# Start-up rework of a fused attention, pooling and MoE kernel: constant loads, query projection order, Sqrt warm-ups and the Pool/other split of expert low parts

A Trainium2 kernel in raw Bass, reviewed for correctness before it was run.

## The reference

~~~python
import math
import jax, jax.numpy as jnp
from jax import lax
import numpy as np
D_MODEL = 1024
BATCH = 1
SEQ = 256
DEPTH = 1
HEAD_DIM = 64
NSA_HEADS = 8
NSA_KV_GROUPS = 2
NSA_Q_PER_GROUP = NSA_HEADS // NSA_KV_GROUPS
NSA_WIDTH = NSA_HEADS * HEAD_DIM
KV_WIDTH = NSA_KV_GROUPS * HEAD_DIM
CMP_BLOCK = 32
CMP_STRIDE = 16
SEL_BLOCK = 64
SEL_TOPN = 8
FORCE_BONUS = 1000.0
WINDOW = 512
Q_BLOCK = 128
SEL_Q_BLOCK = 64
POOL_WINDOWS = (2, 4, 8, 16)
POOL_GROUP = 64
POOL_WIDTH = POOL_GROUP * len(POOL_WINDOWS)
MEM_HEADS = 4
MEM_WIDTH = MEM_HEADS * HEAD_DIM
N_BRANCH = 3
IN_WIDTHS = (NSA_WIDTH, 6 * KV_WIDTH, 3 * NSA_HEADS, POOL_WIDTH, MEM_WIDTH, N_BRANCH * D_MODEL)
IN_WIDTH = NSA_WIDTH + 6 * KV_WIDTH + 3 * NSA_HEADS + POOL_WIDTH + MEM_WIDTH + N_BRANCH * D_MODEL
N_EXPERTS = 32
TOP_K = 4
D_FF = 1024
SWIGLU_LIMIT = 7.0
SWIGLU_ALPHA = 1.702
ROPE_THETA = 10000.0
EPS = 1e-5
NEG_INF = -1e30
TINY = 1e-30
kernel_name = "hybrid_nsa_pool_memxattn_moe"
def rms_norm(x, g):
    xf = x.astype(jnp.float32)
    y = xf * lax.rsqrt(jnp.mean(xf * xf, axis=-1, keepdims=True) + EPS)
    return (y * g.astype(jnp.float32)).astype(x.dtype)
def rope(x, pos):
    half = HEAD_DIM // 2
    inv = ROPE_THETA ** (-jnp.arange(half, dtype=jnp.float32) / half)
    ang = pos.astype(jnp.float32)[:, None] * inv[None, :]
    cos = jnp.cos(ang)[None, :, None, :]
    sin = jnp.sin(ang)[None, :, None, :]
    xf = x.astype(jnp.float32)
    x1, x2 = xf[..., :half], xf[..., half:]
    return jnp.concatenate([x1 * cos - x2 * sin, x2 * cos + x1 * sin], axis=-1).astype(x.dtype)
def masked_softmax(s, mask):
    s = jnp.where(mask, s.astype(jnp.float32), NEG_INF)
    m = jnp.max(s, axis=-1, keepdims=True)
    e = jnp.where(mask, jnp.exp(s - m), 0.0)
    return e / jnp.maximum(jnp.sum(e, axis=-1, keepdims=True), TINY)
def nsa_compressed(q, k, v, cmp_pos, cmp_w1, cmp_w2):
    B, S = q.shape[0], q.shape[1]
    nc = (S - CMP_BLOCK) // CMP_STRIDE + 1
    tok = jnp.arange(nc)[:, None] * CMP_STRIDE + jnp.arange(CMP_BLOCK)[None, :]
    def compress(t, i):
        blk = t[:, tok] + cmp_pos[i][None, None, :, None, :]
        hid = jax.nn.silu(jnp.einsum('bnlgd,lde->bnge', blk, cmp_w1[i]))
        return jnp.einsum('bnge,ef->bngf', hid, cmp_w2[i])
    kc = compress(k, 0)
    vc = compress(v, 1)
    qg = q.reshape(B, S, NSA_KV_GROUPS, NSA_Q_PER_GROUP, HEAD_DIM)
    s = jnp.einsum('bsghd,bngd->bghsn', qg, kc) * (HEAD_DIM ** -0.5)
    t = jnp.arange(S)
    blk_end = jnp.arange(nc) * CMP_STRIDE + CMP_BLOCK - 1
    mask = blk_end[None, :] <= t[:, None]
    p = masked_softmax(s, mask)
    o = jnp.einsum('bghsn,bngd->bsghd', p.astype(vc.dtype), vc)
    return o, jnp.sum(p, axis=2)
def nsa_select_indices(p_grp, S):
    nc = p_grp.shape[-1]
    nsb = S // SEL_BLOCK
    i = jnp.arange(nc)
    j = jnp.arange(nsb)
    overlap = ((i[:, None] * CMP_STRIDE <= j[None, :] * SEL_BLOCK + SEL_BLOCK - 1)
               & (i[:, None] * CMP_STRIDE + CMP_BLOCK - 1 >= j[None, :] * SEL_BLOCK)).astype(jnp.float32)
    score = jnp.einsum('bgsn,nj->bgsj', p_grp, overlap)
    t = jnp.arange(S)
    cur = t // SEL_BLOCK
    valid = j[None, :] * SEL_BLOCK <= t[:, None]
    forced = (j[None, :] == 0) | (j[None, :] == cur[:, None]) | (j[None, :] == cur[:, None] - 1)
    score = jnp.where(valid, score + jnp.where(forced, FORCE_BONUS, 0.0), -1.0)
    _, idx = lax.top_k(score, min(SEL_TOPN, nsb))
    return idx
def nsa_selected(q, k, v, idx):
    B, S = q.shape[0], q.shape[1]
    n = idx.shape[-1]
    nsb = S // SEL_BLOCK
    kb = k.reshape(B, nsb, SEL_BLOCK, NSA_KV_GROUPS, HEAD_DIM).transpose(0, 3, 1, 2, 4)
    vb = v.reshape(B, nsb, SEL_BLOCK, NSA_KV_GROUPS, HEAD_DIM).transpose(0, 3, 1, 2, 4)
    gather = jax.vmap(jax.vmap(lambda tbl, ids: tbl[ids]))
    m_len = n * SEL_BLOCK
    def chunk(c):
        start = c * SEL_Q_BLOCK
        qc = lax.dynamic_slice_in_dim(q, start, SEL_Q_BLOCK, axis=1).reshape(
            B, SEL_Q_BLOCK, NSA_KV_GROUPS, NSA_Q_PER_GROUP, HEAD_DIM)
        ic = lax.dynamic_slice_in_dim(idx, start, SEL_Q_BLOCK, axis=2)
        flat = ic.reshape(B, NSA_KV_GROUPS, SEL_Q_BLOCK * n)
        kg = gather(kb, flat).reshape(B, NSA_KV_GROUPS, SEL_Q_BLOCK, m_len, HEAD_DIM)
        vg = gather(vb, flat).reshape(B, NSA_KV_GROUPS, SEL_Q_BLOCK, m_len, HEAD_DIM)
        kpos = (ic[..., None] * SEL_BLOCK + jnp.arange(SEL_BLOCK)).reshape(B, NSA_KV_GROUPS, SEL_Q_BLOCK, m_len)
        qpos = start + jnp.arange(SEL_Q_BLOCK)
        mask = (kpos <= qpos[:, None])[:, :, None]
        s = jnp.einsum('bqghd,bgqmd->bghqm', qc, kg) * (HEAD_DIM ** -0.5)
        p = masked_softmax(s, mask)
        return jnp.einsum('bghqm,bgqmd->bqghd', p.astype(vg.dtype), vg)
    o = lax.map(chunk, jnp.arange(S // SEL_Q_BLOCK))
    return o.transpose(1, 0, 2, 3, 4, 5).reshape(B, S, NSA_KV_GROUPS, NSA_Q_PER_GROUP, HEAD_DIM)
def nsa_window(q, k, v):
    B, S = q.shape[0], q.shape[1]
    kp = jnp.pad(k, ((0, 0), (WINDOW, 0), (0, 0), (0, 0)))
    vp = jnp.pad(v, ((0, 0), (WINDOW, 0), (0, 0), (0, 0)))
    span = WINDOW + Q_BLOCK
    def chunk(c):
        start = c * Q_BLOCK
        qc = lax.dynamic_slice_in_dim(q, start, Q_BLOCK, axis=1).reshape(
            B, Q_BLOCK, NSA_KV_GROUPS, NSA_Q_PER_GROUP, HEAD_DIM)
        kc = lax.dynamic_slice_in_dim(kp, start, span, axis=1)
        vc = lax.dynamic_slice_in_dim(vp, start, span, axis=1)
        qpos = start + jnp.arange(Q_BLOCK)
        kpos = start - WINDOW + jnp.arange(span)
        diff = qpos[:, None] - kpos[None, :]
        mask = (diff >= 0) & (diff < WINDOW) & (kpos[None, :] >= 0)
        s = jnp.einsum('bqghd,bkgd->bghqk', qc, kc) * (HEAD_DIM ** -0.5)
        p = masked_softmax(s, mask)
        return jnp.einsum('bghqk,bkgd->bqghd', p.astype(vc.dtype), vc)
    o = lax.map(chunk, jnp.arange(S // Q_BLOCK))
    return o.transpose(1, 0, 2, 3, 4, 5).reshape(B, S, NSA_KV_GROUPS, NSA_Q_PER_GROUP, HEAD_DIM)
def pool_mixer(u, w_pool, pool_scale):
    B, S, _ = u.shape
    uf = u.astype(jnp.float32)
    c = jnp.pad(jnp.cumsum(uf, axis=1), ((0, 0), (1, 0), (0, 0)))
    t = jnp.arange(S)
    groups = []
    for gi, w in enumerate(POOL_WINDOWS):
        sl = slice(gi * POOL_GROUP, (gi + 1) * POOL_GROUP)
        lo = jnp.maximum(t + 1 - w, 0)
        cg = c[..., sl]
        cnt = (t + 1 - lo).astype(jnp.float32)
        groups.append((cg[:, t + 1] - cg[:, lo]) / cnt[None, :, None] - uf[..., sl])
    z = jnp.stack(groups, axis=2)
    z = jnp.einsum('bsgc,gce->bsge', z, w_pool.astype(jnp.float32)).reshape(B, S, POOL_WIDTH)
    return (z * pool_scale.astype(jnp.float32)).astype(u.dtype)
def memory_xattn(q, mem_n, w_mem_kv):
    B, S, _ = q.shape
    M = mem_n.shape[1]
    kv = (mem_n @ w_mem_kv).reshape(B, M, 2, MEM_HEADS, HEAD_DIM)
    qh = q.reshape(B, S, MEM_HEADS, HEAD_DIM)
    s = jnp.einsum('bshd,bmhd->bhsm', qh, kv[:, :, 0]) * (HEAD_DIM ** -0.5)
    p = jax.nn.softmax(s.astype(jnp.float32), axis=-1)
    o = jnp.einsum('bhsm,bmhd->bshd', p.astype(kv.dtype), kv[:, :, 1])
    return o.reshape(B, S, MEM_WIDTH)
def clamped_swiglu(gu):
    gate, up = gu[..., :D_FF], gu[..., D_FF:]
    gate = jnp.minimum(gate, SWIGLU_LIMIT)
    up = jnp.clip(up, -SWIGLU_LIMIT, SWIGLU_LIMIT)
    return (up + 1.0) * (gate * jax.nn.sigmoid(SWIGLU_ALPHA * gate))
def moe_ffn(h, w_router, b_router, w_gate_up, b_gate_up, w_down, b_down):
    B, S, D = h.shape
    hf = h.reshape(B * S, D)
    logits = (hf @ w_router + b_router).astype(jnp.float32)
    top_val, top_idx = lax.top_k(logits, TOP_K)
    weights = jax.nn.softmax(top_val, axis=-1)
    combine = jnp.sum(jax.nn.one_hot(top_idx, N_EXPERTS, dtype=jnp.float32) * weights[..., None], axis=1)
    out = jnp.zeros_like(hf)
    for e in range(N_EXPERTS):
        y = clamped_swiglu(hf @ w_gate_up[e] + b_gate_up[e]) @ w_down[e] + b_down[e]
        out = out + combine[:, e:e + 1].astype(hf.dtype) * y
    return out.reshape(B, S, D)
def setup_inputs(seed: int = 0) -> dict:
    key = jax.random.key(seed)
    ks = jax.random.split(key, 24)
    f32 = jnp.float32
    def nrm(k, shape, scale):
        return jax.random.normal(k, shape, f32) * scale
    L = DEPTH
    return {
        "x": nrm(ks[0], (BATCH, SEQ, D_MODEL), 1.0),
        "mem": nrm(ks[1], (BATCH, 256, D_MODEL), 1.0),
        "norm_mix": 1.0 + nrm(ks[2], (L, D_MODEL), 0.02),
        "norm_mem": 1.0 + nrm(ks[3], (L, D_MODEL), 0.02),
        "w_in": nrm(ks[4], (L, D_MODEL, IN_WIDTH), D_MODEL ** -0.5),
        "cmp_pos": nrm(ks[5], (L, 2, CMP_BLOCK, HEAD_DIM), 0.1),
        "cmp_w1": nrm(ks[6], (L, 2, CMP_BLOCK, HEAD_DIM, HEAD_DIM), (CMP_BLOCK * HEAD_DIM) ** -0.5),
        "cmp_w2": nrm(ks[7], (L, 2, HEAD_DIM, HEAD_DIM), HEAD_DIM ** -0.5),
        "w_pool": nrm(ks[8], (L, len(POOL_WINDOWS), POOL_GROUP, POOL_GROUP), POOL_GROUP ** -0.5),
        "pool_scale": 1.0 + nrm(ks[9], (L, POOL_WIDTH), 0.02),
        "w_mem_kv": nrm(ks[10], (L, D_MODEL, 2 * MEM_WIDTH), D_MODEL ** -0.5),
        "w_up_nsa": nrm(ks[11], (L, NSA_WIDTH, D_MODEL), NSA_WIDTH ** -0.5),
        "w_up_pool": nrm(ks[12], (L, POOL_WIDTH, D_MODEL), POOL_WIDTH ** -0.5),
        "w_up_mem": nrm(ks[13], (L, MEM_WIDTH, D_MODEL), MEM_WIDTH ** -0.5),
        "w_out": nrm(ks[14], (L, D_MODEL, D_MODEL), D_MODEL ** -0.5),
        "norm_ffn": 1.0 + nrm(ks[15], (L, D_MODEL), 0.02),
        "w_router": nrm(ks[16], (L, D_MODEL, N_EXPERTS), D_MODEL ** -0.5),
        "b_router": nrm(ks[17], (L, N_EXPERTS), 0.01),
        "w_gate_up": nrm(ks[18], (L, N_EXPERTS, D_MODEL, 2 * D_FF), D_MODEL ** -0.5),
        "b_gate_up": nrm(ks[19], (L, N_EXPERTS, 2 * D_FF), 0.01),
        "w_down": nrm(ks[20], (L, N_EXPERTS, D_FF, D_MODEL), D_FF ** -0.5),
        "b_down": nrm(ks[21], (L, N_EXPERTS, D_MODEL), 0.01),
        "norm_final": 1.0 + nrm(ks[22], (D_MODEL,), 0.02),
    }
def reference(x, mem, norm_mix, norm_mem, w_in, cmp_pos, cmp_w1, cmp_w2, w_pool, pool_scale,
              w_mem_kv, w_up_nsa, w_up_pool, w_up_mem, w_out, norm_ffn, w_router, b_router,
              w_gate_up, b_gate_up, w_down, b_down, norm_final):
    B, S, D = x.shape
    pos = jnp.arange(S)
    split_points = []
    acc = 0
    for w in IN_WIDTHS[:-1]:
        acc += w
        split_points.append(acc)
    for l in range(DEPTH):
        h = rms_norm(x, norm_mix[l])
        proj = h @ w_in[l]
        q, kv, nsa_gate, pool_in, q_mem, merge_gate = jnp.split(proj, split_points, axis=-1)
        q = q.reshape(B, S, NSA_HEADS, HEAD_DIM)
        kv = kv.reshape(B, S, 6, NSA_KV_GROUPS, HEAD_DIM)
        k_cmp, v_cmp = kv[:, :, 0], kv[:, :, 1]
        k_sel, v_sel = rope(kv[:, :, 2], pos), kv[:, :, 3]
        k_win, v_win = rope(kv[:, :, 4], pos), kv[:, :, 5]
        q_rot = rope(q, pos)
        o_cmp, p_grp = nsa_compressed(q, k_cmp, v_cmp, cmp_pos[l], cmp_w1[l], cmp_w2[l])
        sel_idx = nsa_select_indices(p_grp, S)
        o_sel = nsa_selected(q_rot, k_sel, v_sel, sel_idx)
        o_win = nsa_window(q_rot, k_win, v_win)
        g = jax.nn.sigmoid(nsa_gate.astype(jnp.float32)).astype(x.dtype).reshape(
            B, S, NSA_KV_GROUPS, NSA_Q_PER_GROUP, 3)
        o_nsa = (g[..., 0:1] * o_cmp + g[..., 1:2] * o_sel + g[..., 2:3] * o_win).reshape(B, S, NSA_WIDTH)
        o_pool = pool_mixer(pool_in, w_pool[l], pool_scale[l])
        o_mem = memory_xattn(q_mem, rms_norm(mem, norm_mem[l]), w_mem_kv[l])
        mg = jax.nn.sigmoid(merge_gate.astype(jnp.float32)).astype(x.dtype).reshape(B, S, N_BRANCH, D)
        merged = (mg[:, :, 0] * (o_nsa @ w_up_nsa[l])
                  + mg[:, :, 1] * (o_pool @ w_up_pool[l])
                  + mg[:, :, 2] * (o_mem @ w_up_mem[l]))
        x = x + merged @ w_out[l]
        x = x + moe_ffn(rms_norm(x, norm_ffn[l]), w_router[l], b_router[l],
                        w_gate_up[l], b_gate_up[l], w_down[l], b_down[l])
    return rms_norm(x, norm_final)
_drawn_inputs = setup_inputs
def setup_inputs(seed=0):
    import zlib
    import numpy as np
    out = dict(_drawn_inputs(seed))
    spreads = {}
    factors = {'norm_mem': 6.997,
     'b_gate_up': 28.413,
     'b_down': 32.602,
     'norm_final': 7.99,
     'cmp_pos': 8.0,
     'pool_scale': 8.0,
     'norm_ffn': 3.609,
     'b_router': 7.311}
    for name, (base, spread) in spreads.items():
        noise = np.random.default_rng([zlib.crc32(name.encode()), seed]).standard_normal(out[name].shape)
        drawn = base * np.exp(spread * noise) if base else spread * noise
        out[name] = __import__('jax').numpy.asarray(drawn.astype(out[name].dtype))
    for name, factor in factors.items():
        out[name] = (out[name] * factor).astype(out[name].dtype)
    return out
~~~

## The kernel before

This version passed the check below.

Parts that the change does not touch are left out, as marked.

~~~python
from contextlib import ExitStack
import numpy as np
import concourse.bass as bass
from concourse import mybir
F32 = mybir.dt.float32
F32R = mybir.dt.float32r
BF16 = mybir.dt.bfloat16
I32 = mybir.dt.int32
U32 = mybir.dt.uint32
ALU = mybir.AluOpType
ACT = mybir.ActivationFunctionType
AX = mybir.AxisListType.X
P = 128
D = 1024
T = 256
KD = D // P
NT = T // P
HD = 64
HEADS = 8
GROUPS = 2
MEM_HEADS = 4
SCALE = HD ** -0.5
CMP_BLOCK, CMP_STRIDE = 32, 16
HALF = CMP_BLOCK // 2
NC = (T - CMP_BLOCK) // CMP_STRIDE + 1
CP = 32
POOL_WINDOWS = (2, 4, 8, 16)
PAD = 16
EPS = 1e-5
NEG = -1e30
TINY = 1e-30
LIMIT, ALPHA = 7.0, 1.702
NE = 32
FF = 1024
TOPK = 4
SLOTS = 64
ROUNDS = T // SLOTS
NCOL = ROUNDS * NE
Q0, KV0, NG0, PO0, QM0, MG0 = 0, 512, 1280, 1304, 1560, 1816
NGATE = 3 * HEADS
CONSTS = {}
# ... lines 42 to 49 left out
NCONST = _lay_out()
NF = CONSTS["b_ident"][0]
def constants():
# ... lines 53 to 74 left out
    put("slot", np.tile(np.arange(P) % SLOTS, (P, 1)))
    put("iota", np.tile(np.arange(NE), (P, 1)))
# ... lines 77 to 79 left out
    put("b_cmp", np.where(seen, 0.0, NEG))
    put("b_causal", np.where(p[None, :] <= p[:, None], 0.0, NEG))
    put("b_before", p[:, None] < p[None, :])
    put("b_ones", np.ones((P, P)))
    put("b_expert", (p[:, None] % NE == np.arange(NE)[None, :]) & (p[:, None] < 3 * NE))
    return c
UNITS = [("nsa", h, v) for h in range(HEADS) for v in range(2)] + [("mem", h, 0) for h in range(MEM_HEADS)]
NU = len(UNITS)
NMG = 24
def fillers(u):
    return range(NMG * u // NU, NMG * (u + 1) // NU)
CHUNKS = [(w, kh) for w in ("q", "kv1", "kv2", "pq", "memkv") for kh in range(2)]
CHUNKS += [(f"mg{j}", kh) for j in range(6) for kh in range(2)]
CHUNKS += [("upn", 0), ("uppm", 0), ("upn", 1), ("uppm", 1)]
CHUNKS += [("out", i) for i in range(4)]
RAW = 6
EXPERT_CHUNKS = 12
SPLIT = 4
POOL_LO = (2, 6, 10)
def lo_step(i):
    mine = [c for c in range(EXPERT_CHUNKS) if (c in POOL_LO) == (i in POOL_LO)]
    return i in POOL_LO, mine.index(i), len(mine)
RING = (0, 1, RAW, RAW + 1, 2, 3, 4, 5)
assert len(CHUNKS) % RAW == 0 and 2 * EXPERT_CHUNKS % len(RING) == 0 and EXPERT_CHUNKS % SPLIT == 0
def job_order():
    jobs, turn = [], [0]
    def work(*names):
        for n in names:
            jobs.append((n, 2 + turn[0] % 6))
            turn[0] += 1
    work("vec", "xT0", "xT1", "xT2", "xT3", "qA", "qB", "kcv", "ksw", "vsw", "mT0", "mT1", "mT2", "mT3",
         "ng", "swA", "swB", "swk", "pool", "qm", "hid", "km", "kcvc", "vm", "zp",
         "cs00", "cs01", "cs10", "cs11", "S0", "S1", "ct")
    for u in range(NU):
        if u + 2 < NU:
            work(f"S{u + 2}")
        work(f"T{u}")
        work(*[f"mg{j}" for j in fillers(u)])
        if u >= 1 and first_of_pair(u - 1):
            pair = pair_of(u - 1)
            jobs.append((f"o{pair}", pair % 2))
    work(*[f"up{b}{q}" for q in range(4) for b in range(3)])
    jobs.extend((f"acc{b}", b) for b in range(4))
    turn[0] = 0
    for n in ("hT00", "hT01", "hT10", "hT11", "lg0", "lg1", "cs", "cnt", "cbT"):
        jobs.append((n, 4 + turn[0] % 4))
        turn[0] += 1
    return jobs
def pair_of(u):
    kind, h, _ = UNITS[u]
# ... lines 130 to 140 left out
LAST_USE = {"q": "qB", "kv1": "vsw", "kv2": "ng", "pq": "qm", "memkv": "vm"}
# ... lines 142 to 156 left out
JOBS, BANK_USES = job_table()
def build(nc, ins, out):
    with ExitStack() as ctx:
        sb = lambda name, shape, dt=F32: ctx.enter_context(nc.sbuf_tensor(name, shape, dt))
        sem = lambda name: ctx.enter_context(nc.semaphore(name))
        raw = sb("raw", [P, RAW, 4, 512])
        cst = sb("cst", [P, NF])
        cb = sb("cb", [P, NCONST - NF], BF16)
        hpart = sb("hpart", [P, 3, NT, D], BF16)
        cbT = sb("cbT", [NE, T])
        bdn = sb("bdn", [NE, D])
        bparts = sb("bparts", [96, 2 * FF], BF16)
        pos = sb("pos", [P, NT, NCOL])
        wgt = sb("wgt", [P, NT, NCOL])
        rounds = sb("rounds", [1, 1], I32)
        comb = sb("comb", [P, NT, NE])
        rtm = sb("rtm", [P, NT, NE])
        cntb = sb("cntb", [1, 8])
        stat = sb("stat", [P, 16])
        def const(name):
            lo, hi = CONSTS[name]
            return cb[:, lo - NF:hi - NF] if lo >= NF else cst[:, lo:hi]
        with ExitStack() as early:
            se = lambda name, shape, dt=F32: early.enter_context(nc.sbuf_tensor(name, shape, dt))
            sigw = se("sigw", [P, 24 * T])
            cstage = se("cstage", [P, NCONST - NF])
            prow = se("prow", [HALF, 2, P])
            vcol = se("vcol", [P, 96])
            w2 = se("w2", [HD, 2, HD])
            kswap = se("kswap", [P, 2, T])
            wpbd = se("wpbd", [P, 2, P])
            qraw = se("qraw", [P, 4, T])
            qrot = se("qrot", [P, 4, T])
            kcv = se("kcv", [P, 2, T])
            kraw = se("kraw", [P, 2, T])
            krot = se("krot", [P, 2, T])
            vnat = se("vnat", [P, NT, 2, P])
# ... lines 194 to 257 left out
        ps = ctx.enter_context(nc.psum_tensor("ps", [P, 8, 512], F32))
# ... lines 259 to 292 left out
        def taken(eng, name):
            bank, use = JOBS[name]
            eng.wait_ge(free[bank], use + 1)
        def full_of(name):
            return full[JOBS[name][0]]
        def free_of(name):
# ... lines 299 to 304 left out
        landed_before = counts + [0] * (len(RING) - RAW)
        def arrived(eng, w, i):
            c = chunk_at[(w, i)]
            eng.wait_ge(landed[c % RAW], arrived_at[(w, i)])
            return raw[:, c % RAW]
        w_in = ins["w_in"][0].rearrange("(k p) n -> p k n", p=P)
        w_memkv = ins["w_mem_kv"][0].rearrange("(k p) n -> p k n", p=P)
        w_upn = ins["w_up_nsa"][0].rearrange("(k p) n -> p k n", p=P)
        w_upp = ins["w_up_pool"][0].rearrange("(k p) n -> p k n", p=P)
        w_upm = ins["w_up_mem"][0].rearrange("(k p) n -> p k n", p=P)
        w_o = ins["w_out"][0].rearrange("(k p) n -> p k n", p=P)
        w_gu = ins["w_gate_up"][0].rearrange("e (k p) n -> e p k n", p=P)
        w_dn = ins["w_down"][0].rearrange("e (k p) n -> e p k n", p=P)
        x_d = ins["x"][0].rearrange("(t p) d -> p t d", p=P)
        mem_d = ins["mem"][0].rearrange("(t p) d -> p t d", p=P)
        out_d = out[0].rearrange("(t p) d -> p t d", p=P)
        def expert_chunk(e, i):
# ... lines 322 to 331 left out
            return s, raw[:, s] if s < RAW else raw2[:, s - RAW]
        def chunk_landed(eng, n, par, i):
            j = EXPERT_CHUNKS * par + i
            s = RING[j % len(RING)]
            per_expert = 16 * EXPERT_CHUNKS // len(RING)
            eng.wait_ge(landed[s], n * per_expert + (landed_before[s] + 16 * (j // len(RING) + 1) - par * per_expert))
        def split(eng, n, i):
            by_pool, at, per_expert = lo_step(i)
            eng.wait_ge(e_lo[by_pool], n * per_expert + (at + 1))
        def y_out(t):
            return raw[:, t, 0:2, :].rearrange("p a b -> p (a b)")
        block = ctx.enter_context(nc.Block())
        @block.sync
        def _(sp):
            sources = {"kv1": (KV0, 512), "kv2": (KV0 + 512, NG0 + NGATE - KV0 - 512), "pq": (PO0, 512)}
            sources.update({f"mg{j}": (MG0 + 512 * j, 512) for j in range(6)})
            for t in range(NT):
                sp.dma_start(x_sb[:, t, :], x_d[:, t, :]).then_inc(s_x[t], 16)
            for c, (w, i) in enumerate(CHUNKS):
                s = c % RAW
                if (w, i) == ("kv1", 0):
                    sp.dma_start(mem_sb[:, :, :], mem_d).then_inc(s_mem, 16)
                if c >= RAW:
                    computed(sp, last_use(*CHUNKS[c - RAW]))
                if w in sources:
                    c0, n = sources[w]
                    sp.dma_start(raw[:, s, :, 0:n], w_in[:, 4 * i:4 * i + 4, c0:c0 + n]).then_inc(landed[s], 16)
                elif w == "q":
                    for k in range(4):
                        for g in range(GROUPS):
                            dst = raw[:, s, k].rearrange("p (h g d) -> p h g d", h=4, g=GROUPS)[:, :, g]
                            c0 = Q0 + 4 * HD * g
                            src = w_in[:, 4 * i + k, c0:c0 + 4 * HD].rearrange("p (h d) -> p h d", h=4)
                            sp.dma_start(dst, src).then_inc(landed[s], 16)
                elif w == "memkv":
                    sp.dma_start(raw[:, s], w_memkv[:, 4 * i:4 * i + 4, :]).then_inc(landed[s], 16)
                elif w == "upn":
                    sp.dma_start(raw[:, s], w_upn[:, :, 512 * i:512 * i + 512]).then_inc(landed[s], 16)
                elif w == "uppm":
                    sp.dma_start(raw[:, s, 0:2], w_upp[:, :, 512 * i:512 * i + 512]).then_inc(landed[s], 16)
                    sp.dma_start(raw[:, s, 2:4], w_upm[:, :, 512 * i:512 * i + 512]).then_inc(landed[s], 16)
                else:
                    k, col = 4 * (i % 2), 512 * (i // 2)
                    sp.dma_start(raw[:, s], w_o[:, k:k + 4, col:col + 512]).then_inc(landed[s], 16)
            def load(n, par, i):
                s, dst = ring_slot(par, i)
                sp.dma_start(dst, expert_chunk(n if isinstance(n, int) else n % NE, i)).then_inc(landed[s], 16)
            def load_expert(n, par):
                for i in range(EXPERT_CHUNKS):
                    if i < len(RING):
                        by_pool, at, per_expert = lo_step(i - len(RING) + EXPERT_CHUNKS)
                        sp.wait_ge(e_lo[by_pool], n * per_expert + (at + 1 - per_expert))
                    else:
                        split(sp, n, i - len(RING))
                    load(n, par, i)
            for i in range(EXPERT_CHUNKS):
# ... lines 388 to 392 left out
                else:
                    sp.wait_ge(s_mrg, 4)
                load(0, 0, i)
            sp.wait_ge(s_rounds, 1)
            more_rounds = sp.value_load(rounds[0:1, 0:1], min_val=0, max_val=ROUNDS - 1)
            with sp.Fori(0, more_rounds * (NE // 2) + (NE // 2 - 1)) as i:
# ... lines 399 to 401 left out
            for t in range(NT):
                sp.wait_ge(s_fin, t + 1)
                sp.dma_start(out_d[:, t, :], y_out(t)).then_inc(s_out, 16)
            sp.wait_ge(s_out, 16 * NT)
        @block.tensor
        def _(pe):
            ident = const("ident")
            b_ident = const("b_ident")
            def project(name, parts):
                o = start(pe, name)
                for j, (w, lhs) in enumerate(parts):
                    for k in range(KD):
                        m = pe.matmul(o[:, j * T:(j + 1) * T], lhs(arrived(pe, w, k // 4), k % 4), xT[:, k, :],
                                      start=(k == 0), stop=(k == KD - 1), skip_group_check=True)
                m.then_inc(full_of(name), 1)
            pe.wait_ge(s_const, 16)
            pe.wait_ge(s_vec, 16 * 4)
            o = start(pe, "vec")
            pe.transpose(o[:, 0:18], vrow[:, :], ident[0:18, 0:18])
            for i in range(2):
                m = pe.transpose(o[:, 32 + HALF * i:32 + HALF * (i + 1)], prow[:, i], ident[0:HALF, 0:HALF])
            m.then_inc(full_of("vec"), 1)
            def transposes(prefix, src, ready, count):
                pe.wait_ge(ready, count)
                for j in range(4):
                    o = start(pe, f"{prefix}{j}")
                    for kk in range(2):
                        for t in range(NT):
                            k = 2 * j + kk
                            m = pe.transpose(o[:, kk * T + t * P:kk * T + t * P + P], src[:, t, k * P:(k + 1) * P], ident)
                    m.then_inc(full_of(f"{prefix}{j}"), 1)
            transposes("xT", xn, s_xn, 2)
            for j in range(4):
                taken(pe, f"xT{j}")
            cols = lambda c: (lambda w, k: w[:, k, c:c + P])
            project("qA", [("q", cols(0)), ("q", cols(P))])
            project("qB", [("q", cols(2 * P)), ("q", cols(3 * P))])
            project("kcv", [("kv1", cols(0)), ("kv1", cols(P))])
            project("ksw", [("kv1", cols(2 * P)), ("kv2", cols(0))])
            o = start(pe, "vsw")
            for t in range(NT):
                for v, (w, c) in enumerate((("kv1", 3 * P), ("kv2", P))):
                    for k in range(KD):
                        m = pe.matmul(o[:, (2 * t + v) * P:(2 * t + v + 1) * P], xT[:, k, t * P:(t + 1) * P],
                                      arrived(pe, w, k // 4)[:, k % 4, c:c + P],
                                      start=(k == 0), stop=(k == KD - 1), skip_group_check=True)
            m.then_inc(full_of("vsw"), 1)
            transposes("mT", mem_sb, s_xn, 4)
            o = start(pe, "ng")
            for t in range(NT):
                for k in range(KD):
                    m = pe.matmul(o[:, t * NGATE:(t + 1) * NGATE], xT[:, k, t * P:(t + 1) * P],
                                  arrived(pe, "kv2", k // 4)[:, k % 4, 2 * P:2 * P + NGATE],
                                  start=(k == 0), stop=(k == KD - 1), skip_group_check=True)
            m.then_inc(full_of("ng"), 1)
            for name, src, job in (("swA", qraw[:, 0:2], "qA"), ("swB", qraw[:, 2:4], "qB"), ("swk", kraw[:, :], "ksw")):
                taken(pe, job)
                o = start(pe, name)
                m = pe.matmul(o[:, :], const("swap"), src.rearrange("p a t -> p (a t)"), start=True, stop=True)
                m.then_inc(full_of(name), 1)
            project("pool", [("pq", cols(0)), ("pq", cols(P))])
            project("qm", [("pq", cols(2 * P)), ("pq", cols(3 * P))])
            o = start(pe, "hid")
            pe.wait_ge(s_cmp, 16 * 5)
            for i in range(2):
                pe.wait_ge(s_blk, 2 * i + 2)
                for l in range(HALF):
                    m = pe.matmul(o[0:HD, GROUPS * NC * i:GROUPS * NC * (i + 1)], w1[:, i, l, :],
                                  blk[:, i, l].rearrange("p g n -> p (g n)"),
                                  start=(l == 0), stop=(l == HALF - 1), skip_group_check=True)
            m.then_inc(full_of("hid"), 1)
            for j in range(4):
                taken(pe, f"mT{j}")
            o = start(pe, "km")
            for j in range(2):
                for k in range(KD):
                    m = pe.matmul(o[:, j * T:(j + 1) * T], arrived(pe, "memkv", k // 4)[:, k % 4, j * P:(j + 1) * P],
                                  memT[:, k, :], start=(k == 0), stop=(k == KD - 1), skip_group_check=True)
            m.then_inc(full_of("km"), 1)
            pe.wait_ge(s_hid, 1)
            o = start(pe, "kcvc")
# ... lines 483 to 485 left out
            for g in range(GROUPS):
                m = pe.matmul(o[:, P + HD * g:P + HD * (g + 1)], hrep[:, g].rearrange("p a n -> p (a n)"), w2[:, 1, :],
                              start=True, stop=True, skip_group_check=True)
            m.then_inc(full_of("kcvc"), 1)
            o = start(pe, "vm")
            for t in range(NT):
                for k in range(KD):
                    m = pe.matmul(o[:, t * T:(t + 1) * T], memT[:, k, t * P:(t + 1) * P],
                                  arrived(pe, "memkv", k // 4)[:, k % 4, T:2 * T],
                                  start=(k == 0), stop=(k == KD - 1), skip_group_check=True)
            m.then_inc(full_of("vm"), 1)
            pe.wait_ge(s_z, 1)
            pe.wait_ge(s_pw, 16 * 4)
            pe.wait_ge(s_zeros, 1)
            o = start(pe, "zp")
            for j in range(2):
                m = pe.matmul(o[:, j * T:(j + 1) * T], wpbd[:, j, :], zt[:, j, :], start=True, stop=True,
                              skip_group_check=True)
            m.then_inc(full_of("zp"), 1)
            taken(pe, "kcvc")
            pe.wait_ge(s_cb, 1)
            for t in range(NT):
                for g in range(GROUPS):
# ... lines 509 to 511 left out
                    for h in range(4):
                        pe.matmul(o[:, 16 * h:16 * h + NC], qraw[rows, h, t * P:(t + 1) * P], kc[rows, 0:NC],
                                  start=True, stop=False, skip_group_check=True)
                        m = pe.matmul(o[:, 16 * h:16 * h + NC], b_ident, const("b_cmp")[:, t * NC:(t + 1) * NC],
                                      start=False, stop=True, skip_group_check=True)
                    m.then_inc(full_of(name), 1)
            def scores(u):
                kind, h, v = UNITS[u]
# ... lines 520 to 528 left out
                else:
# ... lines 530 to 533 left out
                    for t in range(NT):
# ... lines 535 to 537 left out
                        m = pe.matmul(o[:, at + t * P:at + n], b_ident, const("b_causal"),
                                      start=False, stop=True, skip_group_check=True)
                m.then_inc(full_of(f"S{u}"), 1)
            def turn(u):
                pe.wait_ge(s_pr, u + 1)
                kind = UNITS[u][0]
                o = start(pe, f"T{u}")
                for src, dst in transposed(kind):
                    m = pe.transpose(o[:, dst:dst + P], pbuf[:, u % 3, src:src + P], ident)
                m.then_inc(full_of(f"T{u}"), 1)
            def values(u):
                kind, h, v = UNITS[u]
# ... lines 550 to 578 left out
                if last:
                    m.then_inc(full_of(name), 1)
            scores(0)
            scores(1)
            pe.wait_ge(s_cp, 1)
            o = start(pe, "ct")
            for g in range(GROUPS):
                for t in range(NT):
                    m = pe.transpose(o[:, (2 * g + t) * P:(2 * g + t + 1) * P],
                                     pc[:, t, 4 * g:4 * g + 4, :].rearrange("p h n -> p (h n)"), ident)
            m.then_inc(full_of("ct"), 1)
            for u in range(NU):
                if u + 2 < NU:
# ... lines 592 to 598 left out
            for q in range(4):
                for b, (w, k0, nk, src) in enumerate((("upn", 0, 4, onsa), ("uppm", 0, 2, opool), ("uppm", 2, 2, omem))):
# ... lines 601 to 606 left out
                    for j in range(2):
                        c = (2 * (q % 2) + j) * P
                        for k in range(nk):
                            m = pe.matmul(o[:, j * T:(j + 1) * T], wt[:, k0 + k, c:c + P], src[:, k, :],
                                          start=(k == 0), stop=(k == nk - 1), skip_group_check=True)
                    m.then_inc(full_of(name), 1)
            pe.wait_ge(s_mrg, 4)
            def turn_h2(t):
                pe.wait_ge(s_h2, t + 1)
                for j in range(2):
                    o = start(pe, f"hT{t}{j}")
                    for kk in range(4):
                        k = 4 * j + kk
                        m = pe.transpose(o[:, kk * P:(kk + 1) * P], h2[:, t, k * P:(k + 1) * P], ident)
                    m.then_inc(full_of(f"hT{t}{j}"), 1)
            for t in range(NT):
                for half in range(2):
# ... lines 624 to 629 left out
                    for k in range(KD):
                        m = pe.matmul(o[:, :], merged[:, k, t * P:(t + 1) * P], arrived(pe, "out", 2 * half + k // 4)[:, k % 4, :],
                                      start=False, stop=(k == KD - 1), skip_group_check=True)
                    m.then_inc(full_of(name), 1)
            pe.wait_ge(s_rt, 32)
            for t in range(NT):
# ... lines 636 to 643 left out
                m = pe.matmul(o[:, 0:NE], ones1[0:1, :], brt[0:1, :], start=False, stop=True, skip_group_check=True)
                m.then_inc(full_of(f"lg{t}"), 1)
            pe.wait_ge(s_sel, 1)
            o = start(pe, "cs")
            pe.matmul(o[:, 0:NE], const("b_before"), selb[:, 0, :], start=True, stop=True, skip_group_check=True)
            pe.matmul(o[:, NE:2 * NE], const("b_ones"), selb[:, 0, :], start=True, stop=False, skip_group_check=True)
            m = pe.matmul(o[:, NE:2 * NE], const("b_before"), selb[:, 1, :], start=False, stop=True, skip_group_check=True)
            m.then_inc(full_of("cs"), 1)
            o = start(pe, "cnt")
            for t in range(NT):
                m = pe.matmul(o[:, 0:NE], const("b_ones"), selb[:, t, :], start=(t == 0), stop=(t == 1),
                              skip_group_check=True)
            m.then_inc(full_of("cnt"), 1)
            o = start(pe, "cbT")
            for t in range(NT):
                m = pe.matmul(o[0:NE, t * P:(t + 1) * P], comb[:, t, :], ident, start=True, stop=True,
                              skip_group_check=True)
            m.then_inc(full_of("cbT"), 1)
            pe.sem_inc(s_over, 1)
            def gather(n, xbank):
# ... lines 664 to 690 left out
            def expert(n, par, last):
                X, Y = ((4, 5), (6, 7)) if par == 0 else ((6, 7), (4, 5))
# ... lines 693 to 740 left out
            gather(0, 5)
            pe.wait_ge(s_init, 3)
            pe.wait_ge(s_rounds, 1)
            more_rounds = pe.value_load(rounds[0:1, 0:1], min_val=0, max_val=ROUNDS - 1)
            with pe.Fori(0, more_rounds * (NE // 2) + (NE // 2 - 1)) as i:
                expert(i * 2, 0, False)
                expert(i * 2 + 1, 1, False)
            taken(pe, "cbT")
            pe.wait_ge(s_bdn, 16)
            for b in range(4):
                pe.matmul(ps[:, b, :], cbT[:, (b // 2) * P:(b // 2 + 1) * P], bdn[:, 512 * (b % 2):512 * (b % 2) + 512],
                          start=False, stop=True, skip_group_check=True)
            expert(more_rounds * NE + (NE - 2), 0, False)
            expert(more_rounds * NE + (NE - 1), 1, True)
            for t in range(NT):
                scatter(more_rounds * NE + NE, 1, t)
        @block.scalar
        def _(act):
            act.dma_start(cst[:, :], ins["consts"][:, 0:NF]).then_inc(s_const, 16)
            act.dma_start(vrow[0:8, :], ins["norm_mix"][0].rearrange("(k p) -> k p", p=P)).then_inc(s_vec, 16)
            act.dma_start(vrow[8:16, :], ins["norm_mem"][0].rearrange("(k p) -> k p", p=P)).then_inc(s_vec, 16)
            act.dma_start(vrow[16:18, :], ins["pool_scale"][0].rearrange("(k p) -> k p", p=P)).then_inc(s_vec, 16)
            act.dma_start(prow[:, :, :], ins["cmp_pos"][0].rearrange("i (l a) d -> l i (a d)", a=2)).then_inc(s_vec, 16)
            def sumsq(src, junk, t, count):
                act.activation(junk, src, ACT.Square, accum_out=stat[:, t:t + 1]).then_inc(s_ss, 1)
                act.wait_ge(s_ss, count)
            def deviation(count, lo, cols=(0, NT)):
                act.wait_ge(s_var, count)
                a = stat[:, lo + 2 + cols[0]:lo + 2 + cols[1]]
                act.activation(a, a, ACT.Sqrt).then_inc(s_sd, 1)
            def take(name, dst, o=None, **kw):
                o = computed(act, name) if o is None else o
                act.activation(dst, o, kw.pop("func", ACT.Copy), **kw).then_inc(free_of(name), 1)
            for t in range(NT):
                act.wait_ge(s_x[t], 16)
                sumsq(x_sb[:, t, :], xn[:, t, :], t, t + 1)
            deviation(1, 0)
            o = computed(act, "vec")
            act.activation(vcol[:, 0:18], o[:, 0:18], ACT.Copy)
            take("vec", vcol[:, 32:32 + CMP_BLOCK], o[:, 32:32 + CMP_BLOCK])
            act.wait_ge(s_mem, 16)
            for t in range(NT):
                sumsq(mem_sb[:, t, :], bufM[:, t * D:(t + 1) * D], 4 + t, t + 3)
            deviation(2, 4)
            take("qA", qraw[:, 0:2].rearrange("p a t -> p (a t)"))
            take("qB", qraw[:, 2:4].rearrange("p a t -> p (a t)"))
            o = computed(act, "kcv")
            act.activation(kcv[:, :].rearrange("p a t -> p (a t)"), o, ACT.Copy)
            act.activation(kswap[HD:P].rearrange("p a t -> p (a t)"), o[0:HD], ACT.Copy)
            take("kcv", kswap[0:HD].rearrange("p a t -> p (a t)"), o[HD:P])
            take("ksw", kraw[:, :].rearrange("p a t -> p (a t)"))
            take("vsw", vnat[:, :].rearrange("p t v d -> p (t v d)"))
# ... lines 793 to 808 left out
            def unit_exp(u):
                act.wait_ge(s_nm, u + 1)
                o = ps[:, JOBS[f"S{u}"][0], :]
                for t, (a, b) in enumerate(spans(UNITS[u][0])):
                    m = act.activation(pbuf[:, u % 3, a:b], o[:, a:b], ACT.Exp, bias=us[:, u % 3, 2 + t:3 + t],
                                       scale=SCALE, accum_out=us[:, u % 3, 4 + t:5 + t])
# ... lines 815 to 868 left out
            for signal in (e_yc, e_st):
                act.sem_inc(signal, 1)
            act.dma_start(gfin[:, :], ins["norm_final"].partition_broadcast(P)).then_inc(s_gf, 16)
            def tokens_hi(n, par, bank):
                act.wait_ge(e_ga, n + 1)
                act.activation(xe[:, par, :, 0:SLOTS], ps[:, bank, :].rearrange("p (k s) -> p k s", s=SLOTS),
                               ACT.Copy).then_inc(e_gah, 1)
            def expert(n, par, last):
                X, Y = ((4, 5), (6, 7)) if par == 0 else ((6, 7), (4, 5))
# ... lines 878 to 912 left out
                sigmoid(1)
                low_rows(3)
                ahead(7)
                ahead(8)
                act_hi(1, Y[0])
                ahead(9)
                ahead(10)
                act.wait_ge(e_mul, n * EXPERT_CHUNKS + EXPERT_CHUNKS)
                act.activation(y_sb[:, :], ps[:, X[0]:X[0] + 2, :].rearrange("p b n -> p (b n)"), ACT.Copy).then_inc(e_yc, 1)
                ahead(11)
            tokens_hi(0, 0, 5)
            act.wait_ge(s_rounds, 1)
            more_rounds = act.value_load(rounds[0:1, 0:1], min_val=0, max_val=ROUNDS - 1)
            with act.Fori(0, more_rounds * (NE // 2) + (NE // 2 - 1)) as i:
                expert(i * 2, 0, False)
                expert(i * 2 + 1, 1, False)
            expert(more_rounds * NE + (NE - 2), 0, False)
            expert(more_rounds * NE + (NE - 1), 1, True)
            act.activation(stat[:, 4:5], stat[:, 0:1], ACT.Sqrt)
            for t in range(NT):
                act.wait_ge(e_sc, more_rounds * (2 * NE) + (2 * NE + 1 + t))
                sumsq(ps[:, 2 * t:2 * t + 2, :].rearrange("p b n -> p (b n)"), y_out(NT + t), 12 + t, t + 7)
                deviation(5 + t, 12, (t, t + 1))
        @block.vector
        def _(dve):
            n_link = [0]
            def link(m):
                n_link[0] += 1
                m.then_inc(s_dve, 1)
                dve.wait_ge(s_dve, n_link[0])
            def variance(lo, squares, count, cols=(0, NT)):
                sums, var = stat[:, lo + cols[0]:lo + cols[1]], stat[:, lo + 2 + cols[0]:lo + 2 + cols[1]]
                dve.wait_ge(s_ss, squares)
                dve.tensor_scalar(var, sums, 1.0 / D, EPS, ALU.mult, ALU.add).then_inc(s_var, 1)
                dve.wait_ge(s_sd, count)
                link(dve.reciprocal(sums, var))
            def sigmoid_of_exp(a):
                link(dve.tensor_scalar(a, a, 1.0, None, ALU.add))
                link(dve.reciprocal(a, a))
            dve.memset(ones1[:, :], 1.0).then_inc(s_zero, 1)
            dve.memset(pc[:, :, :, :], 0.0).then_inc(s_zero, 1)
            link(dve.memset(hrep[:, :, :, :], 0.0))
            variance(0, 2, 1)
            for t in range(NT):
                dve.tensor_scalar(xn[:, t, :], x_sb[:, t, :], stat[:, t:t + 1], None, ALU.mult).then_inc(s_xn, 1)
            taken(dve, "vec")
            def scaled(name, dst, col):
                o = computed(dve, name)
                dve.tensor_tensor(dst, o[:, :].rearrange("p (k t) -> p k t", t=T),
                                  vcol[:, col:col + 2].unsqueeze(2).to_broadcast([P, 2, T]), ALU.mult).then_inc(free_of(name), 1)
            for j in range(4):
                scaled(f"xT{j}", xT[:, 2 * j:2 * j + 2, :], 2 * j)
            variance(4, 4, 2)
            for t in range(NT):
                dve.tensor_scalar(mem_sb[:, t, :], mem_sb[:, t, :], stat[:, 4 + t:5 + t], None, ALU.mult).then_inc(s_xn, 1)
            dve.wait_ge(s_cst2, 16)
            dve.tensor_copy(cb[:, :], cstage[:, :]).then_inc(s_cb, 1)
            for j in range(4):
                scaled(f"mT{j}", memT[:, 2 * j:2 * j + 2, :], 8 + 2 * j)
            taken(dve, "ng")
            sigmoid_of_exp(gates[:, :, :].rearrange("p t n -> p (t n)"))
            dve.wait_ge(s_const, 16)
            for name, job, src, dst in (("swA", "qA", qraw[:, 0:2], qrot[:, 0:2]), ("swB", "qB", qraw[:, 2:4], qrot[:, 2:4]),
                                        ("swk", "ksw", kraw[:, :], krot[:, :])):
                o = computed(dve, name)
# ... lines 978 to 1113 left out
            def expert(n, par, last):
                X, Y = ((4, 5), (6, 7)) if par == 0 else ((6, 7), (4, 5))
# ... lines 1116 to 1183 left out
            more_rounds = dve.value_load(rounds[0:1, 0:1], min_val=0, max_val=ROUNDS - 1)
            with dve.Fori(0, more_rounds * (NE // 2) + (NE // 2 - 1)) as i:
                expert(i * 2, 0, False)
                expert(i * 2 + 1, 1, False)
            expert(more_rounds * NE + (NE - 2), 0, False)
            expert(more_rounds * NE + (NE - 1), 1, True)
            dve.wait_ge(s_gf, 16)
            for t in range(NT):
                variance(12, 7 + t, 5 + t, (t, t + 1))
                dve.scalar_tensor_tensor(y_out(t), ps[:, 2 * t:2 * t + 2, :].rearrange("p b n -> p (b n)"), stat[:, 12 + t:13 + t],
                                         gfin[:, :], ALU.mult, ALU.mult).then_inc(s_fin, 1)
        @block.gpsimd
        def _(pool):
            n_link = [0]
            def link(m):
                n_link[0] += 1
                m.then_inc(s_pool, 1)
                pool.wait_ge(s_pool, n_link[0])
            pool.dma_start(cstage[:, :], ins["consts"][:, NF:NCONST]).then_inc(s_cst2, 16)
            link(pool.memset(wpbd[0:HD, :, HD:P], 0.0))
            link(pool.memset(wpbd[HD:P, :, 0:HD], 0.0))
            for b in pb:
                link(pool.memset(b[:, :, 0:PAD], 0.0))
            pool.sem_inc(s_zeros, 1)
            arrived(pool, "q", 1)
            for g in range(GROUPS):
                rows = slice(HD * g, HD * g + HD)
                for i in range(2):
                    src = ins["cmp_w1"][0, i].rearrange("(l a) d e -> a d l e", a=2)[g]
                    pool.dma_start(w1[rows, i], src).then_inc(s_cmp, 16)
                for j in range(2):
                    pool.dma_start(wpbd[rows, j, rows], ins["w_pool"][0, 2 * j + g]).then_inc(s_pw, 16)
            pool.dma_start(w2[:, :, :], ins["cmp_w2"][0].rearrange("i e f -> e i f")).then_inc(s_cmp, 16)
            pool.dma_start(wrt[:, :, :], ins["w_router"][0].rearrange("(k p) e -> p k e", p=P)).then_inc(s_rt, 16)
            pool.dma_start(brt[:, :], ins["b_router"]).then_inc(s_rt, 16)
            taken(pool, "vec")
            taken(pool, "kcv")
            for i in range(2):
                for odd in range(2):
                    rows = slice(HD * odd, HD * (odd + 1))
                    for g in range(GROUPS):
                        src = kcv if g == odd else kswap
                        tok = src[rows, i, :].rearrange("p (n l a) -> p a l n", a=2, l=CMP_STRIDE // 2)[:, odd]
                        for half in range(2):
# ... lines 1228 to 1243 left out
            pinv = const("pinv").rearrange("p (j t) -> p j t", j=2)
            pool.wait_ge(s_const, 16)
            for j in range(2):
                for rows, src in ((lo, b), (hi, c)):
# ... lines 1248 to 1251 left out
            for i in range(3):
                pool.dma_start(bsrc[NE * i:NE * (i + 1), :], ins["b_gate_up"][0]).then_inc(s_bias, 16)
            pool.dma_start(gffn, ins["norm_ffn"][0].partition_broadcast(P)).then_inc(s_gffn, 16)
            pool.dma_start(bdn[:, :], ins["b_down"][0]).then_inc(s_bdn, 16)
            pool.wait_ge(s_bias, 48)
            for i in range(3):
# ... lines 1258 to 1298 left out
_INS = ["x", "mem", "norm_mix", "norm_mem", "w_in", "cmp_pos", "cmp_w1", "cmp_w2", "w_pool", "pool_scale", "w_mem_kv",
        "w_up_nsa", "w_up_pool", "w_up_mem", "w_out", "norm_ffn", "w_router", "b_router", "w_gate_up", "b_gate_up",
        "w_down", "b_down", "norm_final"]
def kernel(**inputs):
# ... lines 1303 to 1307 left out
    ins = {n[3:]: nc.dram_tensor(n, a.shape, mybir.dt.from_np(a.dtype), kind="ExternalInput").ap()
           for n, a in arrays.items()}
    out = nc.dram_tensor("out", (1, T, D), F32, kind="ExternalOutput").ap()
# ... lines 1311 to 1314 left out
~~~

## The change

The change shortens the time before TensorE has useful work and rebalances the expert phase. The fp32 constants now load from the sync queue behind `x`, and the staged constants load after the first weight chunks. The query projection works through each half of the contraction as it lands, for both `qA` and `qB`, rather than waiting for the second half inside the first tile. A dummy Sqrt on a zeroed `stat` column brings in the activation table early, and Pool takes four of the twelve low-part steps per expert instead of three.

~~~diff
--- before.py
+++ after.py
@@ -94,9 +94,9 @@
 CHUNKS += [("out", i) for i in range(4)]
 RAW = 6
 EXPERT_CHUNKS = 12
 SPLIT = 4
-POOL_LO = (2, 6, 10)
+POOL_LO = (2, 5, 8, 10)
 def lo_step(i):
     mine = [c for c in range(EXPERT_CHUNKS) if (c in POOL_LO) == (i in POOL_LO)]
     return i in POOL_LO, mine.index(i), len(mine)
 RING = (0, 1, RAW, RAW + 1, 2, 3, 4, 5)
@@ -171,9 +171,9 @@
         rounds = sb("rounds", [1, 1], I32)
         comb = sb("comb", [P, NT, NE])
         rtm = sb("rtm", [P, NT, NE])
         cntb = sb("cntb", [1, 8])
-        stat = sb("stat", [P, 16])
+        stat = sb("stat", [P, 24])
         def const(name):
             lo, hi = CONSTS[name]
             return cb[:, lo - NF:hi - NF] if lo >= NF else cst[:, lo:hi]
         with ExitStack() as early:
@@ -346,8 +346,9 @@
             sources = {"kv1": (KV0, 512), "kv2": (KV0 + 512, NG0 + NGATE - KV0 - 512), "pq": (PO0, 512)}
             sources.update({f"mg{j}": (MG0 + 512 * j, 512) for j in range(6)})
             for t in range(NT):
                 sp.dma_start(x_sb[:, t, :], x_d[:, t, :]).then_inc(s_x[t], 16)
+            sp.dma_start(cst[:, :], ins["consts"][:, 0:NF]).then_inc(s_const, 16)
             for c, (w, i) in enumerate(CHUNKS):
                 s = c % RAW
                 if (w, i) == ("kv1", 0):
                     sp.dma_start(mem_sb[:, :, :], mem_d).then_inc(s_mem, 16)
@@ -433,10 +434,18 @@
             transposes("xT", xn, s_xn, 2)
             for j in range(4):
                 taken(pe, f"xT{j}")
             cols = lambda c: (lambda w, k: w[:, k, c:c + P])
-            project("qA", [("q", cols(0)), ("q", cols(P))])
-            project("qB", [("q", cols(2 * P)), ("q", cols(3 * P))])
+            jobs = {"qA": start(pe, "qA"), "qB": start(pe, "qB")}
+            for kh in range(2):
+                w = arrived(pe, "q", kh)
+                for n, (name, o) in enumerate(jobs.items()):
+                    for j in range(2):
+                        for k in range(4 * kh, 4 * kh + 4):
+                            m = pe.matmul(o[:, j * T:(j + 1) * T], cols((2 * n + j) * P)(w, k % 4), xT[:, k, :],
+                                          start=(k == 0), stop=(k == KD - 1), skip_group_check=True)
+                    if kh:
+                        m.then_inc(full_of(name), 1)
             project("kcv", [("kv1", cols(0)), ("kv1", cols(P))])
             project("ksw", [("kv1", cols(2 * P)), ("kv2", cols(0))])
             o = start(pe, "vsw")
             for t in range(NT):
@@ -755,9 +764,8 @@
             for t in range(NT):
                 scatter(more_rounds * NE + NE, 1, t)
         @block.scalar
         def _(act):
-            act.dma_start(cst[:, :], ins["consts"][:, 0:NF]).then_inc(s_const, 16)
             act.dma_start(vrow[0:8, :], ins["norm_mix"][0].rearrange("(k p) -> k p", p=P)).then_inc(s_vec, 16)
             act.dma_start(vrow[8:16, :], ins["norm_mem"][0].rearrange("(k p) -> k p", p=P)).then_inc(s_vec, 16)
             act.dma_start(vrow[16:18, :], ins["pool_scale"][0].rearrange("(k p) -> k p", p=P)).then_inc(s_vec, 16)
             act.dma_start(prow[:, :, :], ins["cmp_pos"][0].rearrange("i (l a) d -> l i (a d)", a=2)).then_inc(s_vec, 16)
@@ -770,8 +778,10 @@
                 act.activation(a, a, ACT.Sqrt).then_inc(s_sd, 1)
             def take(name, dst, o=None, **kw):
                 o = computed(act, name) if o is None else o
                 act.activation(dst, o, kw.pop("func", ACT.Copy), **kw).then_inc(free_of(name), 1)
+            act.wait_ge(s_zero, 1)
+            act.activation(stat[:, 17:18], stat[:, 16:17], ACT.Sqrt)
             for t in range(NT):
                 act.wait_ge(s_x[t], 16)
                 sumsq(x_sb[:, t, :], xn[:, t, :], t, t + 1)
             deviation(1, 0)
@@ -927,9 +937,9 @@
                 expert(i * 2, 0, False)
                 expert(i * 2 + 1, 1, False)
             expert(more_rounds * NE + (NE - 2), 0, False)
             expert(more_rounds * NE + (NE - 1), 1, True)
-            act.activation(stat[:, 4:5], stat[:, 0:1], ACT.Sqrt)
+            act.activation(stat[:, 18:19], stat[:, 16:17], ACT.Sqrt)
             for t in range(NT):
                 act.wait_ge(e_sc, more_rounds * (2 * NE) + (2 * NE + 1 + t))
                 sumsq(ps[:, 2 * t:2 * t + 2, :].rearrange("p b n -> p (b n)"), y_out(NT + t), 12 + t, t + 7)
                 deviation(5 + t, 12, (t, t + 1))
@@ -948,8 +958,9 @@
                 link(dve.reciprocal(sums, var))
             def sigmoid_of_exp(a):
                 link(dve.tensor_scalar(a, a, 1.0, None, ALU.add))
                 link(dve.reciprocal(a, a))
+            dve.memset(stat[:, 16:17], 0.0).then_inc(s_zero, 1)
             dve.memset(ones1[:, :], 1.0).then_inc(s_zero, 1)
             dve.memset(pc[:, :, :, :], 0.0).then_inc(s_zero, 1)
             link(dve.memset(hrep[:, :, :, :], 0.0))
             variance(0, 2, 1)
@@ -1198,15 +1209,15 @@
             def link(m):
                 n_link[0] += 1
                 m.then_inc(s_pool, 1)
                 pool.wait_ge(s_pool, n_link[0])
-            pool.dma_start(cstage[:, :], ins["consts"][:, NF:NCONST]).then_inc(s_cst2, 16)
             link(pool.memset(wpbd[0:HD, :, HD:P], 0.0))
             link(pool.memset(wpbd[HD:P, :, 0:HD], 0.0))
             for b in pb:
                 link(pool.memset(b[:, :, 0:PAD], 0.0))
             pool.sem_inc(s_zeros, 1)
             arrived(pool, "q", 1)
+            pool.dma_start(cstage[:, :], ins["consts"][:, NF:NCONST]).then_inc(s_cst2, 16)
             for g in range(GROUPS):
                 rows = slice(HD * g, HD * g + HD)
                 for i in range(2):
                     src = ins["cmp_w1"][0, i].rearrange("(l a) d e -> a d l e", a=2)[g]
~~~

## The check

The check is the build for the chip, then a run in the instruction-level simulator with its race detector on. The run must end, and the outputs must be finite and agree with the reference within bounds. The ways it can end:

A. it passes
B. a data race: two accesses to the same memory (SBUF, PSUM or DRAM) that nothing orders, a PSUM bank conflict among them
C. a semaphore race: a wait that different increments can meet, or an increment or clear that is not ordered with a wait and can change what the wait sees
D. deadlock or hang: instructions wait on each other for ever, whether the build finds the cycle, the simulator stops, or the run times out
E. NaN or inf turns up in an output or on the way
F. wrong values: finite, but they differ from the reference by more than the check allows
G. a read of memory that was never written or still holds another tile's data, or an access out of bounds
H. the build refuses the kernel: no space, an operand or instruction that the hardware rules do not allow, or a check of the builder such as low-precision accumulation
I. the chip stops the program with an error

## The review, before the run

**Query projection (least trusted).** The old `project` ran k = 0..7 for one column half, then k = 0..7 for the other. Only one accumulation group was open in a bank at a time.

The new loops run `for kh`, then `for n`, then `for j`, then four values of k. The output is `o[:, j * T:(j + 1) * T]` with T = 256 fp32, so j = 0 is bytes 0..1023 and j = 1 is bytes 1024..2047 of one 2 KiB bank. The order within the qA bank is:
- kh=0, j=0: k=0 with start, then k=1..3 accumulate. Columns 0:256 hold the sum over k=0..3.
- kh=0, j=1: k=0 with `start=(k == 0)`. The PSUM page of the Trainium skill says such a matmul clears the written bits of the whole bank in every quadrant it writes. All 128 partitions are written, so the bits of columns 0:256 go clear while their data stays.
- kh=1, j=0: k=4 with start=False finds clear bits and overwrites. k=5..7 then add. Columns 0:256 end as the sum over k=4..7 only.
- kh=1, j=1: its bits are still set, so the sum over all eight k is right.

The same happens in qB. Hence `qraw[:, 0]` and `qraw[:, 2]` lose the first 512 of 1024 contraction rows, which is four of the eight NSA heads. Every value is finite. `skip_group_check=True` switches off the group check that could have objected.

The error feeds the compressed scores, the swapped and rotated queries, and both the selected and window attention. It then reaches the residual, the router logits and the output. Half of a query's energy is missing, so the softmax weights change a good deal and some top-4 expert choices can flip. That should exceed any bound suited to a kernel that splits operands into bf16 parts for accuracy.

**Banks for qA and qB.** `job_order` gives qA bank 7 and qB bank 2, the latter used before by `vec`. Both `start` calls come after the xT jobs are taken, which already need `vcol` from `vec`. Each `full_of(name)` is incremented once, at kh = 1. SP reuses the chunk slots after `qB`, which still comes last. No deadlock or bank conflict.

**s_zero.** DVE now increments it three times, with the `stat` memset first, so `act.wait_ge(s_zero, 1)` covers the read of `stat[:, 16:17]`. Older waits for 1 or 2, in lines not shown, would now be met one memset early. ACT also waits for `s_var`, and PE for `s_xn`. Both are raised by DVE after the `ones1` and `pc` memsets, so order survives.

**stat columns.** The dummy outputs 17 and 18 are read by nobody, and column 16 is written once. The tensor grows by 32 bytes per partition. A space failure is unlikely.

**cst on SP.** There is one DMA and one increment of 16. PE, DVE and Pool still wait on `s_const`.

**cstage after `arrived(pool, "q", 1)`.** SP loads q without depending on Pool, and DVE waits on `s_cst2` before copying. No cycle.

**POOL_LO.** `lo_step` derives the rank and the count per expert, now 4 and 8, from the tuple. For i < 8 the SP wait uses step i+4 of the previous expert, which is the ring slot's former chunk. At n = 0 those targets are zero or less. The Pool and other low-part bodies are not shown, so a hard-coded position there would be a hang or race. That is a lesser risk.

**Chances.** A 6%, B 4%, C 1%, D 3%, E 1%, F 83%, G 1%, H 1%, I 0%.

Forecast: F

## The result

The version gave wrong values.

~~~text
output 0 (1, 256, 1024): relative error 2.014e-02 (under 2e-2 is asked for); farthest at (0, 244, 291): 1.172107219696045 for -3.7891082763671875
~~~

## The repair

A later version passed the same check. Against the failing version:

~~~diff
--- before.py
+++ after.py
@@ -430,27 +430,27 @@
                         for t in range(NT):
                             k = 2 * j + kk
                             m = pe.transpose(o[:, kk * T + t * P:kk * T + t * P + P], src[:, t, k * P:(k + 1) * P], ident)
                     m.then_inc(full_of(f"{prefix}{j}"), 1)
             transposes("xT", xn, s_xn, 2)
             for j in range(4):
                 taken(pe, f"xT{j}")
             cols = lambda c: (lambda w, k: w[:, k, c:c + P])
             jobs = {"qA": start(pe, "qA"), "qB": start(pe, "qB")}
-            for kh in range(2):
-                w = arrived(pe, "q", kh)
-                for n, (name, o) in enumerate(jobs.items()):
-                    for j in range(2):
+            for j in range(2):
+                for kh in range(2):
+                    w = arrived(pe, "q", kh)
+                    for n, (name, o) in enumerate(jobs.items()):
                         for k in range(4 * kh, 4 * kh + 4):
                             m = pe.matmul(o[:, j * T:(j + 1) * T], cols((2 * n + j) * P)(w, k % 4), xT[:, k, :],
                                           start=(k == 0), stop=(k == KD - 1), skip_group_check=True)
-                    if kh:
-                        m.then_inc(full_of(name), 1)
+                        if j and kh:
+                            m.then_inc(full_of(name), 1)
             project("kcv", [("kv1", cols(0)), ("kv1", cols(P))])
             project("ksw", [("kv1", cols(2 * P)), ("kv2", cols(0))])
             o = start(pe, "vsw")
             for t in range(NT):
                 for v, (w, c) in enumerate((("kv1", 3 * P), ("kv2", P))):
                     for k in range(KD):
                         m = pe.matmul(o[:, (2 * t + v) * P:(2 * t + v + 1) * P], xT[:, k, t * P:(t + 1) * P],
                                       arrived(pe, w, k // 4)[:, k % 4, c:c + P],
                                       start=(k == 0), stop=(k == KD - 1), skip_group_check=True)
~~~

## Which parts matter

Each of these was run through the same check:

- only the part of the repair at lines 439 to 442 (from `for kh in range(2):`) of the failing version: failed with a data race ("RaceCondition: Single-core race (core 0) / WRITE(raw) without proper synchronization with prior op READ(raw) which is PE instruction #36, but this WRITE is only synchronized with PE instructions through #35. The current op is SDMA packets on HWDGE queue of SP (qSPDynamicHW) engines 0,1,2,3,4,5,6,7,8,9,10,11,12,13,14,15 (#24 on engine 0). / Prior Instruction I-478 :  PE Matmult wait:S[raw_landed0]>=128 out=[dt.float32@ps_set+3840:[[4096, 128], [1, 256]]] in=[dt.float32@bufB_set:[[2048, 128], [1, 256]], dt.float32@raw_set+128:[[12288, 128], [1, 128]]] star")
- only the part of the repair at lines 446 to 447 (from `if kh:`) of the failing version: gave wrong values, as before

## Why

**The fault.** These loops open two accumulation groups in one PSUM bank at once:

`for kh in range(2):` / `for n, (name, o) in enumerate(jobs.items()):` / `for j in range(2):` / `start=(k == 0)`

A job's tile is 512 fp32 columns wide, which is one full bank. Half j occupies `o[:, j * T:(j + 1) * T]`, 256 columns, so j = 0 and j = 1 share the bank. Both write all 128 partitions.

For qA the order within its bank is:

| step | matmuls | effect |
|---|---|---|
| kh=0, j=0 | k=0 start, k=1..3 | columns 0:256 hold the sum over k=0..3 |
| kh=0, j=1 | k=0 start, k=1..3 | the start clears the written bits of the whole bank, columns 0:256 included; their data stays |
| kh=1, j=0 | k=4..7, no start | k=4 finds clear bits and overwrites; the result is the sum over k=4..7 |
| kh=1, j=1 | k=4..7, no start | the bits of these columns are set; the sum over k=0..7 is right |

qB goes the same way. Column blocks 0 and 2 of the query therefore lose 512 of the 1024 contraction rows. With the `(h g d)` layout of the load, those blocks are heads 0, 2, 4 and 6. Nothing becomes non-finite and nothing stalls. The check reports `relative error 2.014e-02 (under 2e-2 is asked for)`. `skip_group_check=True` is set on these matmuls, so the group check did not apply to them.

**The repair.** Moving `for j in range(2):` outside `for kh` finishes k=0..7 of half 0 in both banks before half 1 issues its start. That start still clears the bits of columns 0:256, but nothing accumulates there any more. This is a cure: the sums themselves become complete. Part of the early start remains, since half 0 of both jobs can still use the first chunk before the second lands.

**The signal lines.** `if j and kh:` cures nothing alone. In the failing version it sits inside the j loop and fires once per job, at j=1 and kh=1, exactly where `if kh:` already fired. That part alone gave wrong values as before.

It must still move with the loops. In the run of the loop part alone, the old `if kh:` falls outside the `for n` loop. It then signals `qB` at the end of j=0 and again at the end of j=1, and never signals `qA`. SP waits for `qB`, the last use of q, before it refills a q slot, so the refill is released one half early.

The message fits this count. There are 3 `vec` transposes, 16 xT transposes and 16 matmuls of j=0, which makes 35. PE instruction #36 is then the first matmul of j=1. Its output `ps_set+3840` is 7·512 + 256, the second half of qA's bank. Its input `raw_set+128` is column block 1 of slot 0.

**Unrelated lines.** `POOL_LO`, the `stat` columns, the dummy Sqrts, the extra `s_zero` increment and the moved `cst` and `cstage` loads are untouched by the repair, and the repaired version passes.

**Not settled.** The error is only about 0.7% over the bound. No run shows how it divides between attention output and changed routing, nor what the version before the change scored.

Another repair would keep the failing loop order and set start only for j=0, k=0. Half 1 would then find its bits clear and overwrite. Not run.

## On a chip

Yes. The PSUM page of the Trainium skill says that on trn2 a second group's start in the same bank and quadrant clears the first group's bits, so its next matmul overwrites the partial sum with no error raised. The chip would return these wrong queries silently.

## The review in hindsight

The review was right in cause and letter. The deciding step was to write out the matmuls in one bank by (kh, j, k) and see that j=1's start falls between the two halves of j=0's sum: "k=4 with start=False finds clear bits and overwrites". The column arithmetic, 2 × 256 fp32 in a 2 KiB bank, made the sharing certain.

One real flaw lies in the size of the effect. "That should exceed any bound suited to a kernel that splits operands into bf16 parts" inferred a tight bound from the style of the kernel. The check asked for 2e-2 and the result was 2.014e-02, so the version came close to passing. The review did not ask how much of the output depends on four query heads. The reference mixes gated attention with two other branches and then adds the residual. That points to dilution, while changed routing in the expert term can work against it; a run is needed for the number.

The worries left open over `s_zero` and `POOL_LO` are answered by the repaired version, which keeps both and passes.

## What to carry to other kernels

When a contraction loop is reordered to use data as it lands, list the matmuls per PSUM bank in issue order and check that no start falls between the first and last matmul of another group in that bank that shares a 32-partition quadrant with it. Disjoint columns do not protect a group, because the start clears the bits of the whole bank in every quadrant it writes; disjoint partitions within one quadrant do not protect it either.

When a loop nest is rotated, recheck which loop each completion signal now belongs to; here the rotation without the signal let a buffer be refilled before its last reads. A wrong sum that is one of several contributions to the output can land close to the tolerance, so a near miss need not mean rounding.
